# A change to a kernel

A Trainium2 kernel in Tile. Each change is traced through the code before it is run; then its result is given, and at the end why.

## The inputs

From the reference program:

~~~python
D_MODEL = 1024
BATCH = 1
SEQ = 256
DEPTH = 2
N_MIXERS = 2
N_SSM_LAYERS = (DEPTH + 1) // 2
N_ATTN_LAYERS = DEPTH // 2
SSM_WIDTH = D_MODEL
SSM_GROUP = 16
SSM_GROUPS = SSM_WIDTH // SSM_GROUP
SSM_STATE = 64
DT_MIN = 1e-3
DT_MAX = 1e-1
HEAD_DIM = 128
N_HEADS = D_MODEL // HEAD_DIM
ATTN_WIDTH = N_HEADS * HEAD_DIM
ROT_DIM = HEAD_DIM // 4
ROPE_THETA = 500000.0
MOBA_BLOCK = 256
MOBA_TOPK = 3
Q_CHUNK = 128
NORM_EPS = 1e-6
kernel_name = "hybrid_s5_moba_interleaved"
_drawn_inputs = setup_inputs
def setup_inputs(seed: int = 0) -> dict:
    key = jax.random.key(seed)
    ks = jax.random.split(key, 20)
    f32 = jnp.float32
    na, nb = N_SSM_LAYERS, N_ATTN_LAYERS
    G, P, C = SSM_GROUPS, SSM_STATE, SSM_GROUP
    x = jax.random.normal(ks[0], (BATCH, SEQ, D_MODEL), f32)
    norm_g = 1.0 + 0.02 * jax.random.normal(ks[1], (DEPTH, D_MODEL), f32)
    ssm_w_in = jax.random.normal(ks[2], (na, D_MODEL, 2 * SSM_WIDTH), f32) * D_MODEL ** -0.5
    ssm_a_re = -0.5 + 0.01 * jax.random.normal(ks[3], (na, G, P), f32)
    ssm_a_im = (jnp.pi * jnp.arange(P, dtype=f32))[None, None, :] + 0.01 * jax.random.normal(ks[4], (na, G, P), f32)
    ssm_log_dt = jax.random.uniform(ks[5], (na, G), f32, minval=float(np.log(DT_MIN)), maxval=float(np.log(DT_MAX)))
    ssm_b_re = jax.random.normal(ks[6], (na, G, P, C), f32) * (2 * C) ** -0.5
    ssm_b_im = jax.random.normal(ks[7], (na, G, P, C), f32) * (2 * C) ** -0.5
    ssm_c_re = jax.random.normal(ks[8], (na, G, C, P), f32) * P ** -0.5
    ssm_c_im = jax.random.normal(ks[9], (na, G, C, P), f32) * P ** -0.5
    ssm_d = jax.random.normal(ks[10], (na, SSM_WIDTH), f32)
    ssm_w_glu = jax.random.normal(ks[11], (na, SSM_WIDTH, SSM_WIDTH), f32) * SSM_WIDTH ** -0.5
    ssm_b_glu = 0.01 * jax.random.normal(ks[12], (na, SSM_WIDTH), f32)
    ssm_w_out = jax.random.normal(ks[13], (na, SSM_WIDTH, D_MODEL), f32) * SSM_WIDTH ** -0.5
    attn_w_in = jax.random.normal(ks[14], (nb, D_MODEL, 4 * ATTN_WIDTH), f32) * D_MODEL ** -0.5
    attn_q_gain = 1.0 + 0.02 * jax.random.normal(ks[15], (nb, HEAD_DIM), f32)
    attn_k_gain = 1.0 + 0.02 * jax.random.normal(ks[16], (nb, HEAD_DIM), f32)
    attn_w_out = jax.random.normal(ks[17], (nb, ATTN_WIDTH, D_MODEL), f32) * ATTN_WIDTH ** -0.5
    return {"x": x, "norm_g": norm_g, "ssm_w_in": ssm_w_in, "ssm_a_re": ssm_a_re,
            "ssm_a_im": ssm_a_im, "ssm_log_dt": ssm_log_dt, "ssm_b_re": ssm_b_re,
            "ssm_b_im": ssm_b_im, "ssm_c_re": ssm_c_re, "ssm_c_im": ssm_c_im,
            "ssm_d": ssm_d, "ssm_w_glu": ssm_w_glu, "ssm_b_glu": ssm_b_glu,
            "ssm_w_out": ssm_w_out, "attn_w_in": attn_w_in, "attn_q_gain": attn_q_gain,
            "attn_k_gain": attn_k_gain, "attn_w_out": attn_w_out}
def setup_inputs(seed=0):
    import zlib
    import numpy as np
    out = dict(_drawn_inputs(seed))
    spreads = {}
    factors = {'norm_g': 7.234,
     'ssm_a_re': 8.0,
     'ssm_a_im': 3.15,
     'ssm_log_dt': 3.205,
     'ssm_b_re': 4.369,
     'ssm_b_im': 4.462,
     'ssm_c_re': 4.43,
     'ssm_c_im': 4.402,
     'ssm_b_glu': 8.0,
     'attn_q_gain': 8.0,
     'attn_k_gain': 8.0}
    for name, (base, spread) in spreads.items():
        noise = np.random.default_rng([zlib.crc32(name.encode()), seed]).standard_normal(out[name].shape)
        drawn = base * np.exp(spread * noise) if base else spread * noise
        out[name] = __import__('jax').numpy.asarray(drawn.astype(out[name].dtype))
    for name, factor in factors.items():
        out[name] = (out[name] * factor).astype(out[name].dtype)
    return out
~~~

## The kernel

This version passes the check below. Parts that the changes do not touch are left out, as marked.

~~~python
# ... lines 1 to 5 stand in the diff
from concourse import mybir
from concourse._compat import with_exitstack
import concourse._compat as _compat
def _warn_once_fixed(msg, *args, **kwargs):
    pass
_compat.warn_once_per_call_stack = _warn_once_fixed
_compat.log.warn_once_per_call_stack = _warn_once_fixed
F = mybir.dt.float32
FR = mybir.dt.float32r
I32 = mybir.dt.int32
# ... lines 16 to 18 left out
D = 1024
S = 256
NG, NC, NP = 64, 16, 64
T = 4
M = S // T
H = 8
HD = 128
# ... lines 26 to 30 left out
C_N = 536
def constants():
    c = np.zeros((128, C_N), np.float32)
    c[:, C_ID:C_ID + 128] = np.eye(128)
    for g in range(NG):
        fq, j = divmod(g, 32)
        jp, j2 = divmod(j, 2)
# ... lines 38 to 44 left out
    for i in range(2):
        pos = (128 * i + np.arange(128)).astype(np.float32)
        ang = (pos[:, None] * inv[None, :]).astype(np.float64)
        co, si = np.cos(ang), np.sin(ang)
        o = C_CS + 64 * i
        c[:, o:o + 64] = np.concatenate([co, co, -si, si], axis=1)
    c[:, C_I16:C_I16 + 16] = np.arange(128)[:, None] % 32 == 16 + np.arange(16)[None, :]
# ... lines 52 to 64 stand in the diff
        e.tensor_tensor(out=o, in0=a, in1=b, op=op)
    def stt(e, o, a, s, b, op0, op1):
        e.scalar_tensor_tensor(o, a, s, b, op0=op0, op1=op1)
    def ts(e, o, a, s1, s2=None, op0=MUL, op1=None):
        if op1 is None:
            e.tensor_scalar(o, a, s1, None, op0=op0)
        else:
            e.tensor_scalar(o, a, s1, s2, op0=op0, op1=op1)
    def act(o, i, f=AF.Copy, **k):
        A.activation(o, i, f, **k)
# ... lines 75 to 85 stand in the diff
        plan.append(ap(w, k * 128 * width + col0, [[width, 128], [1, 1024]]))
    def plan_n(w, width, col0):
        plan.append(ap(w, col0, [[width, 128], [128 * width, 8], [1, 128]]))
# ... lines 89 to 99 left out
    for c in (0, 2, 4, 1, 3, 5):
        for k in range(4):
            plan_cols(w_in2, 4 * D, 512 * c, k)
    for n in range(8):
        plan_n(w_in2, 4 * D, 3 * D + 128 * n)
    for k in range(8):
        plan_rows(w_out2, D, 0, k)
    state = {"load": 0, "split": 16}
    AHEAD = 5
    def load_to(n):
# ... lines 110 to 116 stand in the diff
                dst = dst.rearrange("p (k n) -> p k n", k=src.ap[1][1])
# ... lines 118 to 201 stand in the diff
        p = p4[:, S * (k % 4):S * (k % 4) + S]
        for i in range(2):
            PE.transpose(p[:, 128 * i:128 * i + 128], x8[:, i, 128 * k:128 * k + 128], ident)
# ... lines 205 to 210 left out
    for c in range(2):
        for i in range(2):
            A.activation(junk[:, 0:512], x8[:, i, 512 * c:512 * c + 512], AF.Square,
                         accum_out=ss4[:, 2 * i + c:2 * i + c + 1])
# ... lines 215 to 225 stand in the diff
        v = t[:, o:o + n]
        if len(dims) == 2:
# ... lines 228 to 231 left out
    lx, n1, n2, r1, r2, p1, dt, th, num, den, dn, iv, nr = (cut(sa, 64 * q, 64) for q in range(13))
# ... lines 233 to 236 left out
    ts(V, n2, n1, MAGIC, op0=SUB)
# ... lines 238 to 258 left out
    act(ar, an2, AF.Sin, scale=TWO_PI)
# ... lines 260 to 278 left out
    ax = small([128, 2, 4, 64])
    tt(V, ax[:, :, 3], fu, bc(iv[:, None, :], [128, 2, 64]), MUL)
    m1, m2 = cut(sb, 512, 2, 3, 64), cut(sx, 0, 2, 3, 64)
    for ri, m in ((0, m1), (1, m2)):
# ... lines 283 to 290 stand in the diff
            p = wide()
            pv = p.rearrange("p (c i) -> p c i", c=16)
            for c in range(16):
                PE.transpose(pv[:, c], bn[:, r:r + 2, :, c].rearrange("p r q -> p (r q)"), perm)
            act(d, pv.rearrange("p c i -> p i c"), AF.Copy, scale=(1.0 if r == 0 else sgn))
    def c_turn():
        for d, r in ((cst_, 0), (csw, 1)):
            p = wide()
            for b in range(8):
                PE.transpose(p[:, 128 * b:128 * b + 128], cn[:, b, r:r + 2].rearrange("p r q -> p (r q)"), ident)
            pv = p.rearrange("p (f jp j c) -> p jp f j c", f=2, j=2, c=16)
# ... lines 302 to 308 stand in the diff
        sh = [128, 16, 4, 16]
        t1, t2, X[b] = tmp("t1", 2), tmp("t2", 2), tmp("X", 3)
        v = lambda t: t.rearrange("p (i s c) -> p i s c", i=16, s=4)
        aw = lambda ri: bc(ax[:, ri, :, i].rearrange("p s i -> p i s")[:, :, :, None], sh)
        tt(V, v(t1), aw(0), bc(bst[:, i][:, :, None, :], sh), MUL)
# ... lines 314 to 320 stand in the diff
                o = 512 * h + 128 * q
                PE.transpose(p[:, 128 * q:128 * q + 128], X[b][:, o:o + 128], ident)
            act(XT[b][:, 4 * h:4 * h + 4].rearrange("p a b -> p (a b)"), p)
# ... lines 324 to 326 left out
    def u_step(hf, k):
        if k == 0:
            UA[hf] = [uz(), uz()]
        if k % 2 == 0:
# ... lines 331 to 342 stand in the diff
            if s % 2:
                act(o, i, AF.Copy, scale=rum[:, s:s + 1])
            else:
                ts(V, o, i, rum[:, s:s + 1])
        for b in range(2):
            p = acc()
            for q in range(4):
                j = 8 * b + 2 * q
# ... lines 351 to 357 stand in the diff
    t4 = small([128, 32])
    def rotations(q):
        x = slice(8 * q, 8 * q + 8)
# ... lines 361 to 371 stand in the diff
    for h in range(2):
        ln = slice(64 * h, 64 * h + 64)
        act(t4[ln], tau[ln].rearrange("p (x j) -> p x j", j=2)[:, :, h], AF.Copy, scale=4.0)
        act(a4[ln], mg[ln, 0].rearrange("p (x j) -> p x j", j=2)[:, :, h])
    def y_table(b):
        i = slice(16 * b, 16 * b + 16)
        sh = [128, 16, 4, 16]
        t1, t2 = tmp("t1", 2), tmp("t2", 2)
        v = lambda t: t.rearrange("p (i s c) -> p i s c", i=16, s=4)
        aw = lambda ri: bc(apw[:, ri, :, i].rearrange("p s i -> p i s")[:, :, :, None], sh)
        tt(V, v(t1), aw(0), bc(cst_[:, i][:, :, None, :], sh), MUL)
        tt(G, v(t2), aw(1), bc(csw[:, i][:, :, None, :], sh), MUL)
        act(Y[:, i, 0], cst_[:, i])
        tt(V, Y[:, i, 4:0:-1], v(t1), v(t2), SUB)
# ... lines 386 to 392 stand in the diff
                    xv = X[b].rearrange("p (i x) -> p i x", i=16)
                    PE.matmul(p[32 * ct:32 * ct + 32, 64 * jl:64 * jl + 64], xv[:, i, 32:64],
                              Y[:, 16 * b + i, 0:4].rearrange("p k c -> p (k c)"), start=True, stop=True)
        pv = p[:, 0:256].rearrange("p (j k) -> p j k", j=4)
        x = slice(4 * b, 4 * b + 4)
        act(KS[:, x, 16:64], pv[:, :, 16:64])
        tt(V, KS[:, x, 0:16], pv[:, :, 0:16], dm[:, x], ADD)
    vts = {}
    def ssm_in(b):
        p = wide()
# ... lines 403 to 408 stand in the diff
                        rows = slice(64 * j2, 64 * j2 + 64)
                        PE.matmul(p[rows, o:o + 64], XT[b][rows, 2 * jl + f, 64 * r:64 * r + 64],
                                  U[rows, 4 * b + jl, 64 * f:64 * f + 64], start=True, stop=True)
        vts[b] = p
    PSTS = {}
    pbuf = [tmp(f"P{i}") for i in range(2)]
    def rotate(b):
# ... lines 416 to 422 stand in the diff
        sh = [128, 2, 512]
        v = lambda t: t.rearrange("p (r x) -> p r x", r=2)
        q = v(vts[b])
        t1, t2, t3 = tmp("t1", 2), tmp("t2", 2), tmp("t3")
        tt(V, v(t1), q, bc(ec[:, None, :], sh), MUL)
        tt(V, v(t2), q[:, ::-1], bc(es[:, None, :], sh), MUL)
        tt(V, v(t1)[:, 0], v(t1)[:, 0], v(t2)[:, 0], ADD)
        tt(V, v(t1)[:, 1], v(t1)[:, 1], v(t2)[:, 1], SUB)
        for ri in range(2):
            V.tensor_tensor_scan(v(t2)[:, ri], d0, v(t1)[:, ri], 0.0, op0=MUL, op1=ADD)
        tt(V, v(t1), v(t2), bc(ec[:, None, :], sh), MUL)
        tt(G, v(t3), v(t2)[:, ::-1], bc(es[:, None, :], sh), MUL)
        pb = pbuf[b % 2]
# ... lines 436 to 445 stand in the diff
    def ssm_out(b):
        p = wide()
        for j2 in range(2):
# ... lines 449 to 455 stand in the diff
                            lt, rt = U[rows, jp, 64 * f:64 * f + 64], W[rows, 2 * jp + f]
                        else:
# ... lines 458 to 464 stand in the diff
        for t in range(4):
            PE.transpose(q[:, 128 * t:128 * t + 128], ys[:, t].rearrange("p j c -> p (j c)"), ident)
        for f in range(2):
            n = 4 * f + b
            act(yT[:, n].rearrange("p (m t) -> p t m", t=4),
                q.rearrange("p (t f m) -> p t f m", t=4, f=2)[:, :, f], AF.Gelu_apprx_tanh)
    for t in pbuf:
        G.memset(t.rearrange("p (g m) -> p g m", m=M)[:, :, 0:1], 0.0)
    def w_table(hf):
        Wv = W.rearrange("p (jp f) x -> p jp f x", f=2)
        jp = slice(8 * hf, 8 * hf + 8)
        for s in range(4):
# ... lines 477 to 485 stand in the diff
            load_to(8 + n + AHEAD)
            for k in range(8):
                PE.matmul(p[:, S * (n % 2):S * (n % 2) + S], raw[8 + n][:, 128 * k:128 * k + 128], xT[:, k],
# ... lines 489 to 495 stand in the diff
        u_step(0, k)
    b_turn()
    for k in range(4, 8):
        u_step(0, k)
    u_turn(0)
    x_table(0)
    x_turn(0)
    rotations(0)
    ssm_in(0)
# ... lines 505 to 511 stand in the diff
    rotations(1)
    for k in range(2):
        u_step(1, k)
# ... lines 515 to 521 stand in the diff
    x_table(2)
    rotations(2)
    x_turn(2)
    rotate(1)
    ssm_in(2)
    y_table(0)
    k_table(0)
    x_table(3)
    rotations(3)
    x_turn(3)
    z_pair(0)
    y_table(1)
# ... lines 534 to 540 stand in the diff
    y_table(2)
    k_table(2)
    rotate(3)
# ... lines 544 to 570 stand in the diff
        split_to(16 + n + 2)
        hi, lo = whl[16 + n]
# ... lines 573 to 587 stand in the diff
        gts[n] = (gh, gl)
    def out_step(n, base, accs):
        split_to(base + n + 2)
        hi, lo = whl[base + n]
# ... lines 592 to 602 left out
    def to_lanes(src, hi, lo, gains, ks):
        for k in ks:
            p = acc()
            for i in range(2):
                PE.transpose(p[:, 128 * i:128 * i + 128], src[:, i, 128 * k:128 * k + 128], ident)
# ... lines 608 to 637 stand in the diff
            cs = cst[:, C_CS + 64 * i:C_CS + 64 * i + 64]
            tt(V, rt[:, r, i, 0], cs[:, 0:32], g, MUL)
# ... lines 640 to 648 stand in the diff
            if k % 2 == 0:
                split_to(base + k // 2 + 2)
            hi, lo = whl[base + k // 2]
            cs = slice((k % 2) * 512, (k % 2) * 512 + 512)
            for i in range(2):
                t = slice(128 * i, 128 * i + 128)
                mm3(ps[i], (hh[:, k, t], hl[:, k, t]), (hi[:, cs], lo[:, cs]), k == 0, k == 7)
        return ps
# ... lines 657 to 663 stand in the diff
            ms = small_t([128, 4])
# ... lines 665 to 671 stand in the diff
            tt(V, ra, n[:, :, 0:32], bc(rt[:, r, i, 0][:, None, :], sh), MUL)
            sh2 = [128, 4, 2, 16]
# ... lines 674 to 678 left out
            for h in range(4):
                PE.transpose(p[:, 128 * h:128 * h + 128], n[:, h], ident)
            act(dst[:, 4 * half:4 * half + 4, 128 * i:128 * i + 128],
                p[:, 0:512].rearrange("p (h t) -> p h t", h=4), AF.Copy, scale=gcol[:, r:r + 1])
# ... lines 683 to 695 stand in the diff
        mx = small_t([128, 2])
        V.tensor_reduce(mx[:, 0:1], s[:, 0], axis=mybir.AxisListType.X, op=MAX)
        V.tensor_reduce(mx[:, 1:2], s[:, 1:3].rearrange("p b k -> p (b k)"), axis=mybir.AxisListType.X, op=MAX)
        nm = small_t([128, 2])
        ts(V, nm, mx, -HD ** -0.5)
        sm = small_t([128, 2])
# ... lines 702 to 704 left out
        V.reciprocal(iv_, sm)
        ts(V, s[:, 0], s[:, 0], iv_[:, 0:1])
        ts(V, s[:, 1:3], s[:, 1:3], iv_[:, 1:2])
# ... lines 708 to 714 stand in the diff
        PE.matmul(o, VV[:, 0, hs], pt_[:, 0:256], start=True, stop=False)
        PE.matmul(o[:, 128:256], VV[:, 1, hs], pt_[:, 256:384], start=False, stop=True)
        act(OT[:, h], o)
    for half in range(2):
        for r, dst in ((0, QT), (1, KT)):
# ... lines 720 to 726 left out
    for n in range(8):
        p = acc()
        split_to(56 + n + 2)
        hi, lo = whl[56 + n]
# ... lines 731 to 739 stand in the diff
    for n in range(8):
        out_step(n, 64, oa)
    for i in range(2):
# ... lines 743 to 749 stand in the diff
def kernel(**inputs):
    import concourse.bacc as _bacc
    from concourse.bass_utils import run_bass_kernel_spmd as _run
    nc = _bacc.Bacc("TRN2", target_bir_lowering=False, num_devices=1)
    arrays, args = {}, []
    for name in _INS:
        a = np.ascontiguousarray(inputs[name])
        arrays[f"in_{name}_dram"] = a
        args.append(nc.dram_tensor(f"in_{name}_dram", a.shape, mybir.dt.from_np(a.dtype), kind="ExternalInput").ap())
    c = constants()
    arrays["consts_dram"] = c
    args.append(nc.dram_tensor("consts_dram", c.shape, F, kind="ExternalInput").ap())
    args.append(nc.dram_tensor("out_0_dram", (1, S, D), F, kind="ExternalOutput").ap())
# ... lines 763 to 766 left out
~~~

## The check

Each version is built for the chip and then run in the instruction-level simulator with its race detector on. The run must end, and the outputs must be finite and agree with the reference within bounds. A version can fail by a data race, a semaphore race, a deadlock, NaN or inf, wrong values, a read of memory that it has not written, or a refusal by the build. The simulator fills memory that was never written with NaN and refuses most reads of bytes that still belong to an earlier tile. Tile gives a tile its slot at its first write; tiles of one tag take their slots in the order in which the code first writes them, while other ready work may be reordered; a deadlock over slots is found when the kernel is built.

## Change 1, to the kernel above

~~~diff
--- before.py
+++ after.py
@@ -1,5 +1,5 @@
 import math
-from contextlib import ExitStack
+from contextlib import ExitStack, contextmanager
 import numpy as np
 import concourse.bass as bass
 import concourse.tile as tile
@@ -52,13 +52,202 @@
     c[:64, C_SG], c[64:, C_SG] = -1.0, 1.0
     c[:64, C_SG + 1], c[64:, C_SG + 1] = 1.0, -1.0
     return c
+class Op:
+    __slots__ = ("eng", "calls", "cost", "deps", "nbytes", "i", "kind")
+class Program:
+    MARK = {"PE": 0, "DVE": 1, "ACT": 2, "POOL": 3, "SP": 4}
+    ISSUE = {"SP": 520, "ACT": 650, "POOL": 1050}
+    def __init__(self, sbuf, psum, paper):
+        self.sbuf, self.psum, self.paper = sbuf, psum, paper
+        self.ops, self.seen, self.banks = [], {}, {}
+        self.turn, self.sizes, self.stand, self.last, self.prev, self.users, self.got = {}, {}, {}, {}, {}, {}, {}
+        self.open = None
+    def tile(self, shape, dt=F, name=None, bufs=1, psum=False):
+        n = int(np.prod(shape[1:]))
+        k = self.turn.get(name, 0)
+        self.turn[name] = k + 1
+        slot = f"{name}_{k % bufs}"
+        size = self.sizes.setdefault(name, n)
+        assert n <= size, (name, n, size)
+        t = self.paper.dram_tensor(f"{slot}_as_{k}", (128, size), dt).ap()
+        self.stand[t.tensor.name] = (slot, dt, size, psum)
+        self.last[t.tensor.name] = self.prev.get(slot)
+        self.prev[slot] = t.tensor.name
+        self.users[t.tensor.name] = []
+        t = t[:shape[0], :n]
+        if len(shape) > 2:
+            d = [f"d{j}" for j in range(len(shape) - 1)]
+            t = t.rearrange(f"p ({' '.join(d)}) -> p {' '.join(d)}", **{d[j]: shape[j + 1] for j in range(1, len(d))})
+        return t
+    def real(self, x):
+        if not hasattr(x, "tensor") or x.tensor.name not in self.stand:
+            return x
+        name = x.tensor.name
+        if name not in self.got:
+            slot, dt, size, psum = self.stand[name]
+            self.got[name] = (self.psum if psum else self.sbuf).tile([128, size], dt, name=slot)
+        t = self.got[name]
+        y = bass.AP(tensor=t.tensor, offset=x.offset, ap=[list(d) for d in x.ap])
+        return y if y.dtype == x.dtype else y.bitcast(x.dtype)
+    def engine(self, handle, name):
+        prog = self
+        class Handle:
+            def __getattr__(self, method):
+                return lambda *a, **k: prog.add(handle, name, method, a, k)
+        return Handle()
+    @staticmethod
+    def region(x):
+        row = int(np.prod(x.tensor.shape[1:]))
+        p, f = divmod(int(x.offset), row)
+        idx = np.zeros(1, np.int64) + f
+        for step, n in list(x.ap)[1:]:
+            if step:
+                idx = (idx[:, None] + step * np.arange(n)[None, :]).ravel()
+        bits = np.zeros(row, np.uint8)
+        bits[idx] = 1
+        return x.tensor.name, p, p + x.ap[0][1], int.from_bytes(np.packbits(bits).tobytes(), "big")
+    def add(self, handle, eng, method, a, k):
+        aps = [x for x in a if hasattr(x, "tensor")] + [v for q, v in k.items() if hasattr(v, "tensor") and q not in ("out", "accum_out")]
+        outs = [k[q] for q in ("out", "accum_out") if q in k]
+        if "out" not in k:
+            outs.append(aps.pop(0))
+        onchip = lambda x: x.tensor.name in self.stand
+        n = lambda x: int(np.prod(x.shape[1:]))
+        out = outs[-1]
+        psum = any(onchip(x) and self.stand[x.tensor.name][3] for x in aps + outs)
+        dma = method == "dma_start"
+        if dma:
+            cost = self.ISSUE[eng]
+        elif eng == "PE":
+            if method == "transpose":
+                cost = 107 * aps[0].shape[0] / 128
+            else:
+                m, c = n(aps[0]), n(aps[1])
+                if aps[0].dtype == FR:
+                    cost = 2 + max(c, 256) / 2.4
+                else:
+                    cost = (4 * max(c, m) / 2.4 + (55 if m < 128 else 2)) * m / 128
+                    if m == 32:
+                        cost = 47
+        elif eng == "DVE":
+            two = method in ("tensor_tensor", "scalar_tensor_tensor", "tensor_tensor_scan", "tensor_reduce") or psum
+            cost = (70 if not psum else 125) + n(aps[0] if method == "tensor_reduce" else out) * (6.4 if method == "reciprocal" else 1.04 if two else 0.53)
+        elif eng == "ACT":
+            cost = 95 + 0.83 * n(aps[0]) + (60 if len(aps) > 1 else 0)
+        else:
+            cost = 60 + n(out) * (2.0 if method != "memset" else 0.85)
+        if self.open is None:
+            op = Op()
+            op.eng, op.calls, op.cost, op.deps, op.i = eng, [], 0, {}, len(self.ops)
+            op.nbytes, op.kind = 0, eng + ("q" if dma else "")
+            self.ops.append(op)
+            if self.open is not False and self.grouping:
+                self.open = op
+        else:
+            op = self.open
+        op.calls.append((handle, method, a, k))
+        op.cost += cost
+        if dma:
+            run = out.ap[-1][1] if len(aps[0].ap) > 1 else 1
+            run = min(aps[0].ap[-1][1], out.ap[-1][1]) if aps[0].ap[-1][0] == 1 else 1
+            op.nbytes = int(np.prod(out.shape)) * 4 * (1 if run * 4 >= 512 else 2)
+        for x, w in [(x, False) for x in aps] + [(x, True) for x in outs]:
+            if not onchip(x):
+                continue
+            name, p0, p1, bits = self.region(x)
+            if self.last[name]:
+                for j in self.users[self.last[name]]:
+                    op.deps.setdefault(j, 1)
+            self.users[name].append(op.i)
+            log = self.seen.setdefault(name, [])
+            keep = []
+            for e in log:
+                j, w1, q0, q1, b1 = e
+                hit = (w or w1) and q0 < p1 and p0 < q1 and (bits & b1)
+                if hit and j != op.i:
+                    op.deps[j] = max(op.deps.get(j, 0), 1 + (w1 and not w) + (w1 and w))
+                if not (w and p0 <= q0 and q1 <= p1 and (b1 & ~bits) == 0 and j != op.i):
+                    keep.append(e)
+            keep.append((op.i, w, p0, p1, bits))
+            self.seen[name] = keep
+            if eng == "PE" and w:
+                bank = (name, ((int(x.offset)) % int(np.prod(x.tensor.shape[1:]))) // 512)
+                if self.banks.get(bank, op.i) != op.i:
+                    op.deps.setdefault(self.banks[bank], 0)
+                self.banks[bank] = op.i
+    grouping = False
+    @contextmanager
+    def group(self):
+        self.grouping, self.open = True, None
+        yield
+        self.grouping, self.open = False, None
+    def lag(self, a, b, kind):
+        if a.nbytes:
+            return 1100
+        if a.eng == b.eng:
+            return 0 if kind < 2 or a.eng == "PE" else LAG_SAME.get(a.eng, 60)
+        return LAG.get((a.eng, b.eng), 100)
+    def order(self):
+        ops = self.ops
+        succ = [[] for _ in ops]
+        for o in ops:
+            for j, kind in o.deps.items():
+                succ[j].append((o.i, self.lag(ops[j], o, kind)))
+        way = [0.0] * len(ops)
+        for o in reversed(ops):
+            own = o.cost + (1000 + o.nbytes / 360 if o.nbytes else 0)
+            way[o.i] = own + max([lg + way[j] for j, lg in succ[o.i]], default=0)
+        left = [len(o.deps) for o in ops]
+        ready = [0.0] * len(ops)
+        free = {e: 0.0 for e in self.MARK}
+        wait = {e: [] for e in self.MARK}
+        for o in ops:
+            if not left[o.i]:
+                wait[o.eng].append(o.i)
+        dma, start = 0.0, [0.0] * len(ops)
+        done = 0
+        while done < len(ops):
+            best = None
+            for e, w in wait.items():
+                if not w:
+                    continue
+                t = max(free[e], min(ready[i] for i in w))
+                i = max((i for i in w if ready[i] <= t), key=lambda i: (way[i], -i))
+                if best is None or t < best[0]:
+                    best = (t, e, i)
+            t, e, i = best
+            o = ops[i]
+            wait[e].remove(i)
+            start[i] = t
+            free[e] = end = t + o.cost
+            if o.nbytes:
+                dma = max(dma, end + 600) + o.nbytes / 360
+                end = dma
+            for j, lg in succ[i]:
+                ready[j] = max(ready[j], end + lg)
+                left[j] -= 1
+                if not left[j]:
+                    wait[ops[j].eng].append(j)
+            done += 1
+        self.start, self.way = start, way
+        return sorted(ops, key=lambda o: (start[o.i], o.i))
+    def emit(self):
+        for o in self.order():
+            for handle, method, a, k in o.calls:
+                getattr(handle, method)(*map(self.real, a), **{q: self.real(v) for q, v in k.items()})
+LAG_SAME = {"DVE": 60, "ACT": 60, "POOL": 60}
+LAG = {}
 @with_exitstack
 def body(ctx: ExitStack, tc: tile.TileContext, x, norm_g, w_in1, a_re, a_im, log_dt, b_re, b_im,
          c_re, c_im, d_skip, w_glu, b_glu, w_out1, w_in2, q_gain, k_gain, w_out2, consts, out):
     nc = tc.nc
-    V, A, G, PE = nc.vector, nc.scalar, nc.gpsimd, nc.tensor
-    P = ctx.enter_context(tc.tile_pool(name="persist", bufs=1))
-    PS = ctx.enter_context(tc.tile_pool(name="psum", bufs=1, space=bass.MemoryType.PSUM))
+    ctx.enter_context(tc.manual_schedule())
+    prog = Program(ctx.enter_context(tc.tile_pool(name="sb", bufs=1)),
+                   ctx.enter_context(tc.tile_pool(name="psum", bufs=1, space=bass.MemoryType.PSUM)),
+                   type(nc)("TRN2", target_bir_lowering=False, num_devices=1))
+    V, A, G = prog.engine(nc.vector, "DVE"), prog.engine(nc.scalar, "ACT"), prog.engine(nc.gpsimd, "POOL")
+    PE, SP = prog.engine(nc.tensor, "PE"), prog.engine(nc.sync, "SP")
+    tile_ = prog.tile
     def ap(t, off, dims):
         return bass.AP(tensor=t.tensor, offset=t.offset + off, ap=[list(d) for d in dims])
     def tt(e, o, a, b, op):
@@ -75,11 +264,11 @@
     def bc(a, shape):
         return a.to_broadcast(shape)
     def acc():
-        return PS.tile([128, 512], F, name="acc", bufs=2)
+        return tile_([128, 512], F, name="acc", bufs=2, psum=True)
     def uz():
-        return PS.tile([128, 512], F, name="uz", bufs=2)
+        return tile_([128, 512], F, name="uz", bufs=2, psum=True)
     def wide():
-        return PS.tile([128, 1024], F, name="wide", bufs=2)
+        return tile_([128, 1024], F, name="wide", bufs=2, psum=True)
     plan = []
     raw, whl = {}, {}
     def plan_rows(w, width, col0, k):
@@ -110,7 +299,7 @@
         while state["load"] < min(n, len(plan)):
             i = state["load"]
             state["load"] += 1
-            raw[i] = P.tile([128, 1024], F, name="wr", bufs=AHEAD)
+            raw[i] = tile_([128, 1024], F, name="wr", bufs=AHEAD)
             src = plan[i]
             dst = raw[i]
             if len(src.ap) == 3:
@@ -118,84 +307,85 @@
             elif len(src.ap) == 4:
                 dst = dst.rearrange("p (k f n) -> p k f n", k=2, f=2)
                 for k in range(2):
-                    nc.sync.dma_start(dst[:, k], src[:, k])
+                    SP.dma_start(dst[:, k], src[:, k])
                 continue
-            nc.sync.dma_start(dst, src)
+            SP.dma_start(dst, src)
     def split_to(n):
         while state["split"] < min(n, len(plan)):
             i = state["split"]
             state["split"] += 1
             load_to(i + 1)
-            hi = P.tile([128, 1024], FR, name="X", bufs=3)
-            lo = P.tile([128, 1024], FR, name="xp", bufs=3)
+            hi = tile_([128, 1024], FR, name="X", bufs=3)
+            lo = tile_([128, 1024], FR, name="xp", bufs=3)
             act(hi, raw[i])
             tt(V, lo, raw[i], hi.bitcast(F), SUB)
             whl[i] = (hi, lo)
             load_to(i + AHEAD)
     def mm3(o, lt, rt, start, stop):
         (lh, ll), (rh, rl) = lt, rt
-        PE.matmul(o, lh, rh, start=start, stop=False)
-        PE.matmul(o, lh, rl, start=False, stop=False)
-        PE.matmul(o, ll, rh, start=False, stop=stop)
+        with prog.group():
+            PE.matmul(o, lh, rh, start=start, stop=False)
+            PE.matmul(o, lh, rl, start=False, stop=False)
+            PE.matmul(o, ll, rh, start=False, stop=stop)
     _n = [0]
     def tmp(n, bufs=1):
-        return P.tile([128, 1024], F, name=n, bufs=bufs)
-    def small(shape, dt=F, pool=None):
+        return tile_([128, 1024], F, name=n, bufs=bufs)
+    def small(shape, dt=F):
         _n[0] += 1
-        return (pool or P).tile(shape, dt, name=f"s{_n[0]}")
-    cst = P.tile([128, C_N], F, name="cst")
-    nc.scalar.dma_start(cst, consts)
-    mhalf = P.tile([128, 1], F, name="mhalf")
+        return tile_(shape, dt, name=f"s{_n[0]}")
+    cst = tile_([128, C_N], F, name="cst")
+    A.dma_start(cst, consts)
+    mhalf = tile_([128, 1], F, name="mhalf")
     G.memset(mhalf, -0.5)
-    act(small([128, 1]), mhalf, AF.Sin)
-    x8 = P.tile([128, 2, D], F, name="EC")
+    act(small([128, 1]), mhalf, AF.Silu)
+    x8 = tile_([128, 2, D], F, name="EC")
     for c in range(2):
         for i in range(2):
-            nc.sync.dma_start(x8[:, i, 512 * c:512 * c + 512], ap(x, i * 128 * D + 512 * c, [[D, 128], [1, 512]]))
-    nat = P.tile([128, 5120], F, name="Y")
+            SP.dma_start(x8[:, i, 512 * c:512 * c + 512], ap(x, i * 128 * D + 512 * c, [[D, 128], [1, 512]]))
+    nat = tile_([128, 5120], F, name="Y")
     an = nat[:64, 4608:4864].rearrange("p (r d q) -> p r d q", r=2, d=2)
     ldn = nat[:64, 4864:4865]
     vn = nat[:24, 4866:4994]
-    nc.scalar.dma_start(ldn, ap(log_dt, 0, [[1, 64], [1, 1]]))
+    A.dma_start(ldn, ap(log_dt, 0, [[1, 64], [1, 1]]))
     for r, w in enumerate((a_re, a_im)):
-        nc.scalar.dma_start(an[:, r], ap(w, 0, [[64, 64], [0, 2], [1, 64]]))
-    nc.gpsimd.dma_start(vn[:16], ap(norm_g, 0, [[128, 16], [1, 128]]))
-    nc.gpsimd.dma_start(vn[16:24], ap(b_glu, 0, [[128, 8], [1, 128]]))
+        A.dma_start(an[:, r], ap(w, 0, [[64, 64], [0, 2], [1, 64]]))
+    G.dma_start(vn[:16], ap(norm_g, 0, [[128, 16], [1, 128]]))
+    G.dma_start(vn[16:24], ap(b_glu, 0, [[128, 8], [1, 128]]))
     dk = small([128, 16])
     G.memset(dk, 0.0)
     for ct in range(4):
         j2, f = divmod(ct, 2)
-        nc.gpsimd.dma_start(dk[32 * ct + 16:32 * ct + 32], ap(d_skip, 512 * f + 16 * j2, [[1, 16], [32, 16]]))
+        G.dma_start(dk[32 * ct + 16:32 * ct + 32], ap(d_skip, 512 * f + 16 * j2, [[1, 16], [32, 16]]))
     load_to(1)
     bn = nat[:64, 0:3072].rearrange("p (r q c) -> p r q c", r=3, c=16)
     cn = nat[:, 3072:4608].rearrange("p (b r q) -> p b r q", b=8, r=3)
     for r, w in enumerate((b_re, b_im, b_re)):
-        nc.sync.dma_start(bn[:, r].rearrange("p q c -> p (q c)"), ap(w, 0, [[1024, 64], [1, 1024]]))
+        SP.dma_start(bn[:, r].rearrange("p q c -> p (q c)"), ap(w, 0, [[1024, 64], [1, 1024]]))
         if r < 2:
             load_to(2 + r)
     load_to(4)
     for r, w in enumerate((c_re, c_im, c_re)):
-        nc.sync.dma_start(cn[:, :, r], ap(w, 0, [[64, 128], [8192, 8], [1, 64]]))
+        SP.dma_start(cn[:, :, r], ap(w, 0, [[64, 128], [8192, 8], [1, 64]]))
     ident = cst[:, C_ID:C_ID + 128]
     perm = cst[:64, C_PM:C_PM + 64]
     mask = cst[:, C_MK:C_MK + 128]
     sgn, nsgn = cst[:, C_SG:C_SG + 1], cst[:, C_SG + 1:C_SG + 2]
-    def rstd(ss, n, pool):
+    def rstd(ss, n):
         w = ss.shape[-1]
-        ms = small([128, w], pool=pool)
+        ms = small([128, w])
         ts(V, ms, ss, 1.0 / n, EPS, MUL, ADD)
-        r = small([128, w], pool=pool)
+        r = small([128, w])
         G.tensor_tensor(out=r, in0=ms, in1=bc(mhalf, [128, w]), op=OP.pow)
         return r
     pt = acc()
     pv0 = acc()
     PE.transpose(pv0[:, 0:24], vn, ident[:24, :24])
-    vec = P.tile([128, 24], F, name="vec")
+    vec = tile_([128, 24], F, name="vec")
     V.tensor_copy(vec, pv0[:, 0:24])
     PE.transpose(pt[:, 128:192], bc(ldn, [64, 128]), perm)
     for r in range(2):
         PE.transpose(pt[:, 64 * r:64 * r + 64], an[:, r].rearrange("p d q -> p (d q)"), perm)
-    xT = P.tile([128, 8, S], F, name="xT")
+    xT = tile_([128, 8, S], F, name="xT")
     for k in range(8):
         if k % 4 == 0:
             p4 = wide()
@@ -215,11 +405,11 @@
     ssv = ss4.rearrange("p (i c) -> p i c", c=2)
     ss1 = small([128, 2])
     tt(V, ss1, ssv[:, :, 0], ssv[:, :, 1], ADD)
-    rs1 = rstd(ss1, D, P)
+    rs1 = rstd(ss1, D)
     rum = small([128, 4])
     for i in range(2):
         for f in range(2):
-            nc.gpsimd.dma_start(rum[64 * f + 32 * i:64 * f + 32 * i + 32], rs1[:, i:i + 1])
+            G.dma_start(rum[64 * f + 32 * i:64 * f + 32 * i + 32], rs1[:, i:i + 1])
     sa, sb, sx = tmp("t1", 2), tmp("t2", 2), tmp("X", 3)
     def cut(t, o, *dims):
         n = int(np.prod(dims))
@@ -283,8 +473,8 @@
         tt(V, m, apw[:, :, 1:4], bc(ax[:, ri, 3][:, None, None, :], [128, 2, 3, 64]), MUL)
     tt(V, ax[:, 0, 0:3], m1[:, 0], m2[:, 1], SUB)
     tt(V, ax[:, 1, 0:3], m1[:, 1], m2[:, 0], ADD)
-    bt = P.tile([128, 2, 64, 16], F, name="BW")
-    ct_ = P.tile([128, 2, 64, 16], F, name="yT")
+    bt = tile_([128, 2, 64, 16], F, name="BW")
+    ct_ = tile_([128, 2, 64, 16], F, name="yT")
     bst, bsw, cst_, csw = bt[:, 0], bt[:, 1], ct_[:, 0], ct_[:, 1]
     def b_turn():
         for d, r in ((bst, 0), (bsw, 1)):
@@ -302,7 +492,7 @@
             dv = d.rearrange("p (jp f j) c -> p jp f (j c)", f=2, j=2)
             for f in range(2):
                 act(dv[:, :, f], pv[:, :, f].rearrange("p jp j c -> p jp (j c)"), AF.Copy, scale=(nsgn if r == 0 else 1.0))
-    XT, KS = {}, P.tile([128, 16, 64], F, name="Ks")
+    XT, KS = {}, tile_([128, 16, 64], F, name="Ks")
     X = {}
     def x_table(b):
         i = slice(16 * b, 16 * b + 16)
@@ -314,7 +504,7 @@
         tt(G, v(t2), aw(1), bc(bsw[:, i][:, :, None, :], sh), MUL)
         tt(V, X[b], t1, t2, ADD)
     def x_turn(b):
-        XT[b] = P.tile([128, 8, 128], F, name="xp", bufs=3)
+        XT[b] = tile_([128, 8, 128], F, name="xp", bufs=3)
         for h in range(2):
             p = acc()
             for q in range(4):
@@ -331,12 +521,13 @@
             load_to(4 * hf + k // 2 + AHEAD)
         w = raw[4 * hf + k // 2].rearrange("p (k f n) -> p k f n", k=2, f=2)[:, k % 2]
         for s in range(4):
+          with prog.group():
             for f in range(2):
                 PE.matmul(UA[hf][s // 2][64 * f:64 * f + 64, 256 * (s % 2):256 * (s % 2) + 256],
                           xT[:, k, s:S:4], w[:, f], start=(k == 0 and s % 2 == 0), stop=(k == 7 and s % 2 == 1))
-    U = P.tile([128, 16, 128], F, name="U2")
+    U = tile_([128, 16, 128], F, name="U2")
     def u_turn(hf):
-        um = P.tile([128, 16, 4, 16], F, name="um", bufs=2)
+        um = tile_([128, 16, 4, 16], F, name="um", bufs=2)
         for s in range(4):
             o = um[:, :, s]
             i = UA[hf][s // 2][:, 256 * (s % 2):256 * (s % 2) + 256].rearrange("p (j c) -> p j c", c=16)
@@ -351,7 +542,7 @@
                 PE.transpose(p[:, 128 * q:128 * q + 128], um[:, j:j + 2].rearrange("p j s c -> p (j s c)"), ident)
             jp = 8 * hf + 4 * b
             act(U[:, jp:jp + 4].rearrange("p a b -> p (a b)"), p)
-    EC, ES = (P.tile([128, 32, M], F, name=n) for n in ("EC", "ES"))
+    EC, ES = (tile_([128, 32, M], F, name=n) for n in ("EC", "ES"))
     a4 = small([128, 32])
     quarter = small([128, 1])
     G.memset(quarter, TWO_PI / 4)
@@ -361,11 +552,11 @@
         sh = [128, 8, M]
         mv = cst[:, C_M:C_M + M]
         tt(G, ES[:, x], bc(t4[:, x][:, :, None], sh), bc(mv[:, None, :], sh), MUL)
-        turn = P.tile([128, 8, M], I32, name="ys", bufs=2)
+        turn = tile_([128, 8, M], I32, name="ys", bufs=2)
         act(turn, ES[:, x], AF.Copy, bias=0.25)
         tt(V, EC[:, x], ES[:, x], turn, SUB)
         act(EC[:, x], EC[:, x], AF.Sin, scale=TWO_PI, bias=quarter)
-        turn = P.tile([128, 8, M], I32, name="ys", bufs=2)
+        turn = tile_([128, 8, M], I32, name="ys", bufs=2)
         act(turn, ES[:, x], AF.Copy)
         tt(V, ES[:, x], ES[:, x], turn, SUB)
         act(ES[:, x], ES[:, x], AF.Sin, scale=TWO_PI)
@@ -386,7 +577,8 @@
     def k_table(b):
         p = acc()
         for jl in range(4):
-            for f in range(2):
+            with prog.group():
+              for f in range(2):
                 for j2 in range(2):
                     i = jl * 4 + f * 2 + j2
                     ct = 2 * j2 + f
@@ -403,6 +595,7 @@
         for ri in range(2):
             for jl in range(4):
                 for f in range(2):
+                  with prog.group():
                     for j2 in range(2):
                         r = (ri + j2) % 2
                         o = 512 * r + (jl * 2 + f) * 64
@@ -416,7 +609,7 @@
         x = slice(512 * b, 512 * b + 512)
         ec = EC.rearrange("p a b -> p (a b)")[:, x]
         es = ES.rearrange("p a b -> p (a b)")[:, x]
-        dz = P.tile([128, 8, M], F, name="D0", bufs=2)
+        dz = tile_([128, 8, M], F, name="D0", bufs=2)
         act(dz, bc(a4[:, 8 * b:8 * b + 8][:, :, None], [128, 8, M]))
         A.activation(dz[:, :, 0:1], dz[:, :, 0:1], AF.Copy, scale=0.0)
         d0 = dz.rearrange("p a b -> p (a b)")
@@ -436,10 +629,10 @@
         m4 = lambda t: t.rearrange("p (r g m) -> p r g m", r=2, m=M)
         tt(V, m4(pb)[:, 0, :, 1:], m4(t1)[:, 0, :, :M - 1], m4(t3)[:, 0, :, :M - 1], SUB)
         tt(V, m4(pb)[:, 1, :, 1:], m4(t1)[:, 1, :, :M - 1], m4(t3)[:, 1, :, :M - 1], ADD)
-        st = P.tile([128, 4, 2, 128], F, name="st", bufs=2)
+        st = tile_([128, 4, 2, 128], F, name="st", bufs=2)
         for j2 in range(2):
             for ri in range(2):
-                nc.sync.dma_start(st[64 * ri:64 * ri + 64, :, j2],
+                SP.dma_start(st[64 * ri:64 * ri + 64, :, j2],
                                   v(pb)[64 * j2:64 * j2 + 64, ri].rearrange("p (a x) -> p a x", a=4))
         PSTS[b] = st
     yT = None
@@ -449,7 +642,8 @@
             rows = slice(64 * j2, 64 * j2 + 64)
             for jl in range(4):
                 jp = 4 * b + jl
-                for part in range(2):
+                with prog.group():
+                  for part in range(2):
                     for f in range(2):
                         o = p[64 * f:64 * f + 64, j2 * 512 + jl * 64:j2 * 512 + jl * 64 + 64]
                         if part == 0:
@@ -458,7 +652,7 @@
                             lt = PSTS[b][:, jl, j2, 64 * f:64 * f + 64]
                             rt = Y[:, jp * 4 + f * 2 + j2, 1:5].rearrange("p k c -> p (k c)")
                         PE.matmul(o, lt, rt, start=(part == 0), stop=(part == 1))
-        ys = P.tile([128, 4, 8, 16], F, name="ys", bufs=2)
+        ys = tile_([128, 4, 8, 16], F, name="ys", bufs=2)
         for j2 in range(2):
             act(ys[:, :, j2::2], p[:, 512 * j2:512 * j2 + 256].rearrange("p (j t c) -> p t j c", j=4, t=4))
         q = acc()
@@ -477,9 +671,9 @@
             for ct in range(4):
                 j2, f = divmod(ct, 2)
                 n = (4 - s) * 16
-                nc.sync.dma_start(Wv[64 * j2 + 16 * s:64 * j2 + 16 * s + 16, jp, f, 16 * s:64],
+                SP.dma_start(Wv[64 * j2 + 16 * s:64 * j2 + 16 * s + 16, jp, f, 16 * s:64],
                                   KS[32 * ct + 16:32 * ct + 32, jp, 0:n])
-    zz = P.tile([128, 8, S], F, name="zz")
+    zz = tile_([128, 8, S], F, name="zz")
     def z_pair(m):
         p = uz()
         for n in (2 * m, 2 * m + 1):
@@ -489,7 +683,7 @@
                           start=(k == 0), stop=(k == 7))
         zv = zz[:, 2 * m:2 * m + 2]
         tt(V, zv, p.rearrange("p (a b) -> p a b", a=2), bc(rrow[:, None, :], [128, 2, S]), MUL)
-        th_ = P.tile([128, 2, S], F, name="D0", bufs=2)
+        th_ = tile_([128, 2, S], F, name="D0", bufs=2)
         act(th_, zv, AF.Tanh, scale=0.5)
         stt(V, zv, th_, 1.0, zv, ADD, MUL)
     for k in range(4):
@@ -505,7 +699,7 @@
     pr = acc()
     for i in range(2):
         PE.transpose(pr[:, 128 * i:128 * i + 128], bc(rs1[:, i:i + 1], [128, 128]), ident)
-    rrow = P.tile([128, S], F, name="rrow")
+    rrow = tile_([128, S], F, name="rrow")
     act(rrow, pr[:, :S])
     x_table(1)
     x_turn(1)
@@ -515,7 +709,7 @@
     ssm_in(1)
     rotate(0)
     c_turn()
-    Y = P.tile([128, 64, 5, 16], F, name="Y")
+    Y = tile_([128, 64, 5, 16], F, name="Y")
     for k in range(2, 8):
         u_step(1, k)
     u_turn(1)
@@ -534,7 +728,7 @@
     k_table(1)
     rotate(2)
     ssm_in(3)
-    W = P.tile([128, 32, 64], F, name="BW")
+    W = tile_([128, 32, 64], F, name="BW")
     G.memset(W, 0.0)
     w_table(0)
     z_pair(1)
@@ -544,27 +738,27 @@
     y_table(3)
     k_table(3)
     w_table(1)
-    yT = P.tile([128, 8, S], F, name="yT")
+    yT = tile_([128, 8, S], F, name="yT")
     ssm_out(0)
     ssm_out(1)
     z_pair(2)
     ssm_out(2)
     ssm_out(3)
     z_pair(3)
-    yh = P.tile([128, 8, S], FR, name="ah")
-    yl = P.tile([128, 8, S], FR, name="al")
+    yh = tile_([128, 8, S], FR, name="ah")
+    yl = tile_([128, 8, S], FR, name="al")
     for b in range(4):
         for n in (b, 4 + b):
             act(yh[:, n], yT[:, n])
             tt(V, yl[:, n], yT[:, n], yh[:, n].bitcast(F), SUB)
     for n in range(8):
         stt(V, yT[:, n], yT[:, n], 0.25, zz[:, n], MUL, MUL)
-    h1 = P.tile([128, 2, D], F, name="EC")
+    h1 = tile_([128, 2, D], F, name="EC")
     for i in range(2):
-        nc.sync.dma_start(h1[:, i], ap(x, i * 128 * D, [[D, 128], [1, D]]))
+        SP.dma_start(h1[:, i], ap(x, i * 128 * D, [[D, 128], [1, D]]))
     oa = None
     gts = {}
-    hb = P.tile([128, 8], F, name="hb")
+    hb = tile_([128, 8], F, name="hb")
     ts(V, hb, vec[:, 16:24], 0.5)
     def glu_tile(n):
         p = wide()
@@ -573,15 +767,15 @@
         for k in range(8):
             o = slice(128 * k, 128 * k + 128)
             mm3(p[:, :S], (hi[:, o], lo[:, o]), (yh[:, k], yl[:, k]), k == 0, k == 7)
-        tg = P.tile([128, 1024], F, name="st", bufs=2)[:, :S]
+        tg = tile_([128, 1024], F, name="st", bufs=2)[:, :S]
         act(tg, p[:, :S], AF.Tanh, scale=0.5, bias=hb[:, n:n + 1])
         split_gated(n, tg, 1.0, yT[:, n], ADD)
     def split_gated(n, a, s, b, op0):
-        gt = P.tile([128, 1024], F, name="um", bufs=2)[:, :S]
+        gt = tile_([128, 1024], F, name="um", bufs=2)[:, :S]
         stt(V, gt, a, s, b, op0, MUL)
         if n == 0:
-            gts["h"] = P.tile([128, 8, S], FR, name="U2")
-            gts["l"] = P.tile([128, 8, S], FR, name="BW")
+            gts["h"] = tile_([128, 8, S], FR, name="U2")
+            gts["l"] = tile_([128, 8, S], FR, name="BW")
         gh, gl = gts["h"][:, n], gts["l"][:, n]
         act(gh, gt)
         tt(V, gl, gt, gh.bitcast(F), SUB)
@@ -608,30 +802,30 @@
             g = gains[:, k:k + 1]
             act(hi[:, k], p[:, :S], AF.Copy, scale=g)
             stt(V, lo[:, k], p[:, :S], g, hi[:, k].bitcast(F), MUL, SUB)
-    ss2 = P.tile([128, 4], F, name="ss2")
-    jk = P.tile([128, 1024], F, name="P1")[:, :512]
+    ss2 = tile_([128, 4], F, name="ss2")
+    jk = tile_([128, 1024], F, name="P1")[:, :512]
     for i in range(2):
         for c in range(2):
             hv = h1[:, i, 512 * c:512 * c + 512]
             tt(V, hv, oa[2 * i + c], hv, ADD)
             A.activation(jk, hv, AF.Square, accum_out=ss2[:, 2 * i + c:2 * i + c + 1])
-    ssum = P.tile([128, 2], F, name="ssum")
+    ssum = tile_([128, 2], F, name="ssum")
     sv = ss2.rearrange("p (i c) -> p i c", c=2)
     tt(V, ssum, sv[:, :, 0], sv[:, :, 1], ADD)
-    rs2 = rstd(ssum, D, P)
-    hn = P.tile([128, 2, D], F, name="ES")
+    rs2 = rstd(ssum, D)
+    hn = tile_([128, 2, D], F, name="ES")
     for i in range(2):
         act(hn[:, i], h1[:, i], AF.Copy, scale=rs2[:, i:i + 1])
-    hh = P.tile([128, 8, S], FR, name="ah")
-    hl = P.tile([128, 8, S], FR, name="al")
+    hh = tile_([128, 8, S], FR, name="ah")
+    hl = tile_([128, 8, S], FR, name="al")
     to_lanes(hn, hh, hl, vec[:, 8:16], range(8))
-    qkg = P.tile([128, 2, 32], F, name="qkg")
-    gcol = P.tile([128, 2], F, name="gcol")
+    qkg = tile_([128, 2, 32], F, name="qkg")
+    gcol = tile_([128, 2], F, name="gcol")
     for r, g in enumerate((q_gain, k_gain)):
-        nc.sync.dma_start(qkg[:, r], ap(g, 0, [[0, 128], [1, 32]]))
-        nc.sync.dma_start(gcol[:, r:r + 1], ap(g, 0, [[1, 128], [1, 1]]))
+        SP.dma_start(qkg[:, r], ap(g, 0, [[0, 128], [1, 32]]))
+        SP.dma_start(gcol[:, r:r + 1], ap(g, 0, [[1, 128], [1, 1]]))
     G.memset(gcol[0:32], 1.0)
-    rt = P.tile([128, 2, 2, 2, 32], F, name="rt")
+    rt = tile_([128, 2, 2, 2, 32], F, name="rt")
     for r in range(2):
         g = qkg[:, r]
         for i in range(2):
@@ -640,9 +834,9 @@
             gv = g.rearrange("p (a b) -> p a b", a=2)[:, ::-1]
             tt(V, rt[:, r, i, 1].rearrange("p (a b) -> p a b", a=2),
                cs[:, 32:64].rearrange("p (a b) -> p a b", a=2), gv, MUL)
-    QT = P.tile([128, H, S], F, name="yT")
-    KT = P.tile([128, H, S], F, name="zz")
-    VV = P.tile([128, 2, D], F, name="xT")
+    QT = tile_([128, H, S], F, name="yT")
+    KT = tile_([128, H, S], F, name="zz")
+    VV = tile_([128, 2, D], F, name="xT")
     def chunk(ci, base):
         ps = [acc() for _ in range(2)]
         for k in range(8):
@@ -657,7 +851,7 @@
     def qk_chunk(ps, r, half, dst):
         for i in range(2):
             pv = ps[i].rearrange("p (h d) -> p h d", h=4)
-            s2 = P.tile([128, 4, HD], F, name="ys", bufs=2)
+            s2 = tile_([128, 4, HD], F, name="ys", bufs=2)
             act(s2, pv, AF.Square)
             s4 = small_t([128, 4])
             V.tensor_reduce(s4, s2, axis=mybir.AxisListType.X, op=ADD)
@@ -665,7 +859,7 @@
             ts(V, ms, s4, 1.0 / HD, EPS, MUL, ADD)
             rr = small_t([128, 4])
             G.tensor_tensor(out=rr, in0=ms, in1=bc(mhalf, [128, 4]), op=OP.pow)
-            n = P.tile([128, 4, HD], F, name="D0", bufs=2)
+            n = tile_([128, 4, HD], F, name="D0", bufs=2)
             tt(V, n, pv, bc(rr[:, :, None], [128, 4, HD]), MUL)
             sh = [128, 4, 32]
             ra, rb = small_t(sh), small_t(sh)
@@ -683,13 +877,13 @@
     _m = [0]
     def small_t(shape):
         _m[0] += 1
-        return P.tile(shape, F, name="sm" + "_".join(map(str, shape[1:])), bufs=4)
-    OT = P.tile([128, 5120], F, name="Y")[:, :2048].rearrange("p (h s) -> p h s", h=H)
+        return tile_(shape, F, name="sm" + "_".join(map(str, shape[1:])), bufs=4)
+    OT = tile_([128, 5120], F, name="Y")[:, :2048].rearrange("p (h s) -> p h s", h=H)
     def head(h):
         sc = wide()
         PE.matmul(sc[:, 0:128], QT[:, h, 0:128], KT[:, h, 0:128], start=True, stop=True)
         PE.matmul(sc[:, 128:384], QT[:, h, 128:256], KT[:, h], start=True, stop=True)
-        s = P.tile([128, 1024], F, name="t1", bufs=2)[:, :384].rearrange("p (a b) -> p a b", a=3)
+        s = tile_([128, 1024], F, name="t1", bufs=2)[:, :384].rearrange("p (a b) -> p a b", a=3)
         sv = sc[:, 0:384].rearrange("p (b k) -> p b k", b=3)
         tt(V, s[:, 0:3:2], sv[:, 0:3:2], bc(mask[:, None, :], [128, 2, 128]), ADD)
         V.tensor_copy(s[:, 1], sv[:, 1])
@@ -708,7 +902,7 @@
         p = wide()
         for b in range(3):
             PE.transpose(p[:, 128 * b:128 * b + 128], s[:, b], ident)
-        pt_ = P.tile([128, 1024], F, name="t2", bufs=2)[:, :384]
+        pt_ = tile_([128, 1024], F, name="t2", bufs=2)[:, :384]
         act(pt_, p[:, 0:384])
         o = p[:, 512:768]
         hs = slice(128 * h, 128 * h + 128)
@@ -731,9 +925,9 @@
         for k in range(8):
             o = slice(128 * k, 128 * k + 128)
             mm3(p[:, :S], (hi[:, o], lo[:, o]), (hh[:, k], hl[:, k]), k == 0, k == 7)
-        tg = P.tile([128, 1024], F, name="st", bufs=2)[:, :S]
+        tg = tile_([128, 1024], F, name="st", bufs=2)[:, :S]
         act(tg, p[:, :S], AF.Tanh, scale=0.5)
-        z2 = P.tile([128, 1024], F, name="P0")[:, :S]
+        z2 = tile_([128, 1024], F, name="P0")[:, :S]
         stt(V, z2, tg, 1.0, p[:, :S], ADD, MUL)
         split_gated(n, OT[:, n], 0.5, z2, MUL)
     oa = [acc(), acc(), uz(), uz()]
@@ -743,7 +937,8 @@
         for c in range(2):
             hv = h1[:, i, 512 * c:512 * c + 512]
             tt(V, hv, oa[2 * i + c], hv, ADD)
-            (nc.sync if c else nc.scalar).dma_start(ap(out, i * 128 * D + 512 * c, [[D, 128], [1, 512]]), hv)
+            (SP if c else A).dma_start(ap(out, i * 128 * D + 512 * c, [[D, 128], [1, 512]]), hv)
+    prog.emit()
 _INS = ["x", "norm_g", "ssm_w_in", "ssm_a_re", "ssm_a_im", "ssm_log_dt", "ssm_b_re", "ssm_b_im",
         "ssm_c_re", "ssm_c_im", "ssm_d", "ssm_w_glu", "ssm_b_glu", "ssm_w_out",
         "attn_w_in", "attn_q_gain", "attn_k_gain", "attn_w_out"]
~~~

### Trace

1. Hunks in order.
- Import of `contextmanager`.
- New `Op` and `Program`: stand-in tiles on a paper DRAM object, dependency log, list scheduler, `emit`.
- `body` now enters `tc.manual_schedule()` and wraps the engine handles.
- `acc`, `uz`, `wide` become stand-ins: PSUM, two slots each.
- Every `P.tile` becomes `tile_`, and every `nc.sync`/`nc.gpsimd`/`nc.scalar` DMA becomes `SP`/`G`/`A`.
- The warm-up activation changes from Sin to Silu.
- `rstd` and `small` lose their pool argument.
- `prog.group()` wraps `mm3`, `u_step`, `k_table`, `ssm_in` and `ssm_out`.
- `prog.emit()` closes the body.

2. Do the stand-in sizes fit? `assert n <= size` compares each tile with the first of its name. Y is 5120, then 64*5*16 = 5120. EC is 2*1024, then 32*64, both 2048. BW is 2*64*16, then 32*64, then 8*256, all 2048. ys is 8*64, 4*8*16, 4*128, all 512. st and um are 1024 each time, and D0 is 512 each time. None grows. PSUM needs two banks for acc, two for uz and four for wide, which is eight of eight.

3. Are operands sorted into reads and writes correctly? For `A.activation(junk, x8, AF.Square, accum_out=...)`, `outs` holds the accumulator and then the popped first positional, so both count as writes. For `G.memset(t, 0.0)` the single operand pops out as the write and the POOL cost uses `out`. For `dma_start(dst, src)`, `aps[0]` is the source after the pop. `tensor_tensor(out=...)` leaves both inputs as reads. This part holds.

4. Could reordering break PSUM accumulation? The Trainium skill's PSUM page says `first_mm` clears the bits of a whole bank over the written quadrants. In `u_step` at k = 0, only s = 0 and s = 2 carry start, and s = 1 and s = 3 depend on those clears without sharing columns. The line `op.deps.setdefault(self.banks[bank], 0)` chains every PE write of one tile's bank in program order, so s = 1 cannot pass s = 0. For `ssm_out`, part 0 and part 1 of a pair sit in one group, and the two j2 halves lie in banks 0 and 1. The order of PE writes within a bank survives.

5. What orders the generations of one slot? `slot = f"{name}_{k % bufs}"` fixes the slot at the `tile_` call, by strict rotation. `self.last[...] = self.prev.get(slot)` records the older stand-in. In `add`, `for j in self.users[self.last[name]]: op.deps.setdefault(j, 1)` waits for the users of the older tile. That list contains only operations already added. An older tile read later in program order is missing from it, and the later reader receives no edge relative to the new tile either. The scheme therefore needs every old tile's last use to precede its successor's first use in program order.

6. Test rotation on wr, X and xp. wr has five slots: `z_pair` at n = 0 calls `load_to(13)`, so raw[12] takes slot 2 after raw[7], last used in `u_step(1, 7)` earlier. X: sx is in slot 0, X[0] in 1, X[1] in 2, X[2] in 0, X[3] in 1. `k_table(0)`, the last reader of X[0], stands before `x_table(3)`. xp: XT[3] reuses slot 0 after `ssm_in(0)`. All three meet the condition.

7. Test wide, which has two slots. By visible calls, the p4 pair takes numbers 0 and 1, `b_turn` takes 2 and 3, `ssm_in(0)` takes 4 and `ssm_in(1)` takes 5. The calls then run `rotate(0)`, `c_turn`, the rest of `u_step(1, ...)`, `x_table(2)`, `rotate(1)`. `c_turn` takes 6 and 7. Number 6 is in slot 0, whose old tile vts[0] was read by `rotate(0)`. Number 7 is in slot 1, whose old tile is vts[1], and `q = v(vts[b])` in `rotate(1)` comes later. When the transposes into 7 are added, the users of 5 are only the matmuls of `ssm_in(1)`. The old code let Tile choose the slot at first write, so both c_turn tiles could use the slot freed by `rotate(0)`. Now the slot name forbids that. (An unprinted `wide()` before here could shift the numbers, but two consecutive c_turn tiles always cover both slots, so one of them always lands on vts[1].)

8. In which order would these be emitted? The second c_turn tile becomes ready on PE at the end of the `ssm_in(1)` matmuls, with lag 0 (same engine, kind 1). `rotate(1)` needs that end plus 100, and it competes on DVE with `rotate(0)` and the x tables. The transposes also feed csw, then the y tables and `ssm_out`, a long remaining path. The sort by `start` very probably puts them first. `real` would then request a second `wide_1` tile with one buffer, while the first still has a reader to come.

9. Test st, with `bufs=2`. `rotate(0)` to `rotate(3)` make stand-ins 0 to 3, in slots 0, 1, 0, 1. `PSTS[0]` is read only in `ssm_out(0)`, which follows `w_table(1)`, after both `rotate(2)` and `rotate(3)`. Of the users of st 0, the SP writes of st 2 depend only on its writes, and not on the `ssm_out(0)` matmuls. `ssm_out(0)` also needs W: the BW slot is free only after `x_table(3)`, then comes a memset of 2048 columns, then 16 DMAs of `w_table(0)` at 520 each on SP. That leaves about 10 µs in which the rotation and DMAs of `rotate(2)` can be placed ahead. Tile's own reordering made this legal before, by delaying the third st. Here the order is fixed before Tile sees it.

10. How does Tile meet such an order? Its release of a tile depends on all accessors. The new `st_0` or `wide_1` tile waits for a release that requires a reader placed behind it in the manual order. If both are on different engines, the reader itself may not be blocked by queue order alone, but the waiting write holds up everything behind it on its engine, and the reader may need some of that, as `ssm_out(0)` needs the `w_table(0)` DMAs on SP. That is a slot cycle, found while building.

11. Is the Sin to Silu swap harmful? Its output is an unread `small`, and the input mhalf is written by the memset. It has no effect on results.

12. Weighing: two independent places (vts[1] under c_turn, st 2 under `PSTS[0]`) lack the edge that strict rotation requires, and only a fortunate cost-model order would spare both. The first met is the wide slot. The forecast is a deadlock over slots when the kernel is built.

Verdict before the run: it deadlocks (chance of passing: 8 in 100).

### Result

The version deadlocked.

~~~text
DeadlockException: Deadlock detected!
Tile st_0_865 (needed by I-866, InstDMACopy from kernel.py::237) is waiting for a slot of tag 'st_0' (without tag= or offset=, a tile's tag is its name) of pool 'sb' (bufs=1); all of that tag's slots are held by st_0_574.
If the tiles on a line above must be live at the same time, raise bufs= for their tag or give some of them another tag.
  line 958, in kernel: with tile.TileContext(nc) as tc:
~~~

## Trying a fix

Steps 5 and 9 found this: `st_0_865`, asked for by DMA I-866 through line 237 in `emit`, is a later generation of slot `st_0` while `st_0_574` is still held. Two printed places need mending: the third and fourth `st`, and step 7's second `c_turn` tile over `vts[1]`, which this message does not name.

~~~diff
--- before.py
+++ after.py
@@ -630,4 +630,9 @@
         tt(V, m4(pb)[:, 0, :, 1:], m4(t1)[:, 0, :, :M - 1], m4(t3)[:, 0, :, :M - 1], SUB)
         tt(V, m4(pb)[:, 1, :, 1:], m4(t1)[:, 1, :, :M - 1], m4(t3)[:, 1, :, :M - 1], ADD)
+        if b < 2:
+            store(b)
+    def store(b):
+        v = lambda t: t.rearrange("p (r x) -> p r x", r=2)
+        pb = pbuf[b % 2]
         st = tile_([128, 4, 2, 128], F, name="st", bufs=2)
         for j2 in range(2):
@@ -709,5 +714,4 @@
     ssm_in(1)
     rotate(0)
-    c_turn()
     Y = tile_([128, 64, 5, 16], F, name="Y")
     for k in range(2, 8):
@@ -718,4 +722,5 @@
     x_turn(2)
     rotate(1)
+    c_turn()
     ssm_in(2)
     y_table(0)
@@ -741,5 +746,7 @@
     yT = tile_([128, 8, S], F, name="yT")
     ssm_out(0)
+    store(2)
     ssm_out(1)
+    store(3)
     z_pair(2)
     ssm_out(2)
~~~

Each `st` and `wide` successor is now first used after its predecessor's last recorded reader, so `add` gives the missing edges. `pbuf` keeps the third and fourth results until their copies; `cn` is still read before `y_table(0)` overwrites slot Y. No space is added. The risk is a left-out caller, such as the chunk loop, which may read an older rotated tile late, or a fault that the deadlock hid. Chance of passing: 77 in 100.

The patched version passed the check.

The run confirms that `st` and `wide` can keep two slots once the copies of the third and fourth `st` are recorded after `ssm_out(0)` and `ssm_out(1)`, and `c_turn` after `rotate(1)`; the patched version was not run on a chip. It cures the fault, giving up any copy of the third `st` before `ssm_out(0)` has read the first, and any copy of the fourth before `ssm_out(1)` has read the second. The `c_turn` move was not tested alone. That the "second `c_turn` tile" meets `vts[1]` rests on step 7's numbering.

## Why change 1 failed

The rule is that a slot bound by `slot = f"{name}_{k % bufs}"` needs the last use of its old tile recorded before the first use of the new one. It comes from `for j in self.users[self.last[name]]`, which sees users recorded so far. A use recorded later gets no edge to the new tile, so only the cost model's order decides which comes first, and under `tc.manual_schedule()` that order is the one Tile is given. Before the change Tile bound slots at first write and could delay the third `st` behind the matmuls that read the first.

On a chip. The build stops while the instructions are being ordered, so no program exists and nothing reaches a chip.

The trace in hindsight. The forecast was right. Step 9 decided it, on the rule of step 5. Step 12 is false: "The first met is the wide slot"; the message names `st_0`.

Step 9 stops at st 2; st 3 over `PSTS[1]` lacks the same edge. Its timing and the "very probably" of step 8 were guesses about the cost model, and the tile numbers of step 7 assumed that no unprinted `wide()` call shifts them; its conclusion, as its last sentence says, does not depend on that.

The result settles that the DMA of `rotate(2)` was placed before at least the last read of `PSTS[0]`. It does not show whether the `wide_1` clash would also have deadlocked; that was not run. The patched version removes that clash too: it calls `c_turn` after `rotate(1)`, when both `vts[0]` and `vts[1]` have been read.

To carry over. Where a hand-written scheduler replaces Tile's ordering and binds slots by `k % bufs`, check for each tag that every read of an old tile is recorded before the first write of the tile that takes its slot. Count the tiles alive between writer and last reader: four `PSTS` against `bufs=2`.
